# A change to a kernel

A Trainium2 kernel in raw Bass. Each change is traced through the code before it is run; then its result is given, and at the end why.

## The inputs

From the reference program:

~~~python
D_MODEL = 1024
BATCH = 1
SEQ = 512
DEPTH = 2
N_A_LAYERS = DEPTH // 2
N_B_LAYERS = DEPTH - N_A_LAYERS
SSM_EXPAND = 2
D_INNER = SSM_EXPAND * D_MODEL
SSM_HEAD_DIM = 64
SSM_HEADS = D_INNER // SSM_HEAD_DIM
SSM_GROUPS = 4
SSM_STATE = 128
CONV_WIDTH = 4
CHUNK = 256
CONV_DIM = D_INNER + 2 * SSM_GROUPS * SSM_STATE
SSM_IN_DIM = D_INNER + CONV_DIM + SSM_HEADS
MLA_HEADS = 16
QK_NOPE = 64
QK_ROPE = 32
V_HEAD = 64
Q_LORA = 384
KV_LORA = 256
ROPE_BASE = 10000.0
Q_BLOCK = 128
MLA_IN_DIM = Q_LORA + MLA_HEADS * V_HEAD
EPS = 1e-6
DEPTH_2 = 1
CHUNK_2 = 128
A_WIDTH = D_MODEL
A_HEADS = 8
A_HEAD_DIM = A_WIDTH // A_HEADS
B_WIDTH = D_MODEL
B_GROUPS = 16
B_GROUP_DIM = B_WIDTH // B_GROUPS
CONV_WIDTH_2 = 3
D_FF = ((8 * D_MODEL // 3 + 127) // 128) * 128
N_IN = 2 * A_WIDTH + 3 * B_WIDTH + 2 * D_MODEL
_drawn_inputs = setup_inputs
def setup_inputs(seed=0):
    out = dict(first_inputs(seed))
    for name, value in second_inputs(seed + 1).items():
        if name != "x":
            out[name + "_2"] = value
    return out
def setup_inputs(seed=0):
    import zlib
    import numpy as np
    out = dict(_drawn_inputs(seed))
    spreads = {}
    factors = {'g_pre': 3.906,
     'ssm_conv_b': 4.161,
     'ssm_g_out': 6.064,
     'kv_g_in': 8.0,
     'kv_g_latent': 8.0,
     'mla_g_q': 8.0,
     'g_final': 82.313,
     'sgu_norm_2': 100.375,
     'sgu_b_2': 92.041,
     'ffn2_norm_2': 20.116,
     'ssm_D': 2.926,
     'ffn1_norm_2': 8.0,
     'mix_norm_2': 3.879,
     'conv_w_2': 3.138,
     'w_proj_b_2': 3.172}
    for name, (base, spread) in spreads.items():
        noise = np.random.default_rng([zlib.crc32(name.encode()), seed]).standard_normal(out[name].shape)
        drawn = base * np.exp(spread * noise) if base else spread * noise
        out[name] = __import__('jax').numpy.asarray(drawn.astype(out[name].dtype))
    for name, factor in factors.items():
        out[name] = (out[name] * factor).astype(out[name].dtype)
    return out
~~~

## The kernel

This version passes the check below. Parts that the changes do not touch are left out, as marked.

~~~python
from contextlib import ExitStack
import numpy as np
import concourse.bass as bass
from concourse import mybir
F32 = mybir.dt.float32
F32R = mybir.dt.float32r
BF16 = mybir.dt.bfloat16
I32 = mybir.dt.int32
ACT = mybir.ActivationFunctionType
ALU = mybir.AluOpType
AX = mybir.AxisListType
D = 1024
S = 512
KT = D // 128
EPS = 1e-6
FT = 22
NR = 4
NS = 3
AHEAD = NS - 1
BIG = -3.0e38
SCALE = 96 ** -0.5
OFF = [0, 512, 896, 1152]
POFF = [0, 128, 384, 768]
TOFF = [0, 512, 1024, 896]
MLA_ORDER = [3, 4, 5, 6, 0, 1, 2, 7, 8, 9, 10]
VECS = [("g_pre0", 8), ("g_pre1", 8), ("conv_w", 96), ("conv_b", 24), ("ssm_D", 16), ("g_out", 16),
# ... lines 27 to 29 left out
def vec_columns():
    at, out = 0, {}
    for name, n in VECS:
        out[name] = (at, n)
        at += n
    return out, at
def conv_units(g):
    return [32 + g, 36 + g] + [16 + 4 * g + j for j in range(4)]
def pair_units():
    z, out = 0, []
    for g in range(4):
        rest = conv_units(g + 1) if g < 3 else []
        for j in range(4):
            mine = []
            for i in range(2):
                if rest and not (i == 1 and j % 2 == 1):
                    mine.append(rest.pop(0))
                else:
                    mine.append(z)
                    z += 1
            out.append(mine)
    return out
# ... lines 52 to 77 left out
def turn_pieces():
    rest, out = 2 * np.pi, []
    for _ in range(4):
        e = np.floor(np.log2(rest))
        c = np.floor(rest / 2.0 ** (e - 7)) * 2.0 ** (e - 7)
        out.append(float(c))
        rest -= c
    return out + [float(np.float32(rest))]
class Sem:
    def __init__(self, handle):
        self.handle = handle
        self.count = 0
class Queue:
    def __init__(self, sem):
        self.sem = sem
        self.steps = []
        self.met = {}
    def wait(self, *marks):
        for m in marks:
            if m is None:
                continue
            if isinstance(m, list):
                self.wait(*m)
                continue
            sem, value = m
            if self.met.get(sem, 0) < value:
                self.met[sem] = value
                self.steps.append(lambda e, s=sem.handle, v=value: e.wait_ge(s, v))
    def run(self, make, *marks, mark=True):
        self.wait(*marks)
        if not mark:
            self.steps.append(make)
            return None
        self.sem.count += 1
        self.steps.append(lambda e, s=self.sem.handle: make(e).then_inc(s, 1))
        return (self.sem, self.sem.count)
    def load(self, out, in_, sem, *marks):
        self.wait(*marks)
        sem.count += 16
        self.steps.append(lambda e: e.dma_start(out, in_).then_inc(sem.handle, 16))
        return (sem, sem.count)
    def now(self):
        return (self.sem, self.sem.count)
def build(nc, dr, out):
    top = ExitStack()
    with top:
        def sem(name):
            return Sem(top.enter_context(nc.semaphore(name)))
        def sb(name, shape, dt=F32, stack=top):
            return stack.enter_context(nc.sbuf_tensor(name, shape, dt))
        P = Queue(sem("s_pe"))
        A = Queue(sem("s_act"))
        V = Queue(sem("s_dve"))
        G = Queue(sem("s_pool"))
        L = Queue(sem("s_sp"))
        def mm(o, l, r, start, stop, *after, mark=False):
            return P.run(lambda e: e.matmul(o, l, r, start=start, stop=stop), *after, mark=mark)
        def flip(o, i, ident, *after, mark=False):
            return P.run(lambda e: e.transpose(o, i, ident), *after, mark=mark)
        def act(o, i, f, *after, **kw):
            return A.run(lambda e: e.activation(o, i, f, **kw), *after)
        def tt(o, a, b, op, *after):
            return V.run(lambda e: e.tensor_tensor(o, a, b, op), *after)
        def ts(o, a, s1, s2, op0, op1, *after):
            if s2 is None:
                return V.run(lambda e: e.tensor_scalar(o, a, s1, None, op0), *after)
            return V.run(lambda e: e.tensor_scalar(o, a, s1, s2, op0, op1), *after)
        def stt(o, a, s, b, op0, op1, *after):
            return V.run(lambda e: e.scalar_tensor_tensor(out=o, in0=a, scalar=s, in1=b, op0=op0, op1=op1), *after)
        def recip(o, a, *after):
            return V.run(lambda e: e.reciprocal(o, a), *after)
        def vcopy(o, a, *after):
            return V.run(lambda e: e.tensor_copy(o, a), *after)
# ... lines 151 to 153 left out
        XR = sb("XR", [128, KT, S], F32R)
        XL = sb("XL", [128, KT, S], F32R)
        H = sb("H", [128, KT, S])
        SQ = [sb(f"SQ{i}", [128, S]) for i in range(2)]
        DG = sb("DG", [128, 4, 128])
        ACC = sb("ACC", [128, S])
        TB = sb("TB", [128, S])
        RS = sb("RS", [128, S])
# ... lines 162 to 167 left out
        SV, SS, RN, RQ, RT, RP = [sb(n, [128, 4]) for n in ("SV", "SS", "RN", "RQ", "RT", "RP")]
        gain2 = sb("gain2", [128, KT])
        PB = [top.enter_context(nc.psum_tensor(f"pb{i}", [128, S], F32)) for i in range(8)]
        s_raw = [sem(f"s_raw{i}") for i in range(NR)]
        s_x = [sem(f"s_x{i}") for i in range(KT)]
        s_vec = sem("s_vec")
        s_misc = [sem(f"s_misc{i}") for i in range(4)]
        s_out = sem("s_out")
        def col(name, i=0):
            at = cols[name][0] + i
            return vec[:, at:at + 1]
# ... lines 179 to 182 left out
        def next_slot():
            todo = hooks[:]
            del hooks[:]
            for step in todo:
                step()
        def stream(i):
            for j in range(len(hi), min(i + AHEAD + 1, len(seq))):
                while asked[0] <= j:
                    fetch(asked[0])
                src = raw[j % NR][:, 0:width(j)]
                r, l = wr[j % NS][:, 0:width(j)], wl[j % NS][:, 0:width(j)]
                free = used[j - NS] if j >= NS else None
                hi.append(act(r, src, ACT.Copy, (s_raw[j % NR], 16 * (j // NR + 1)), free))
                next_slot()
                lo.append(tt(l, src, r.bitcast(F32), ALU.subtract, hi[j]))
            while asked[0] < min(i + AHEAD + 1 + NR, len(seq)):
                fetch(asked[0])
        def width(j):
            return dr[seq[j][0]][seq[j][1]].shape[1]
        def fetch(j):
            name, n = seq[j]
            free = [hi[j - NR], lo[j - NR]] if j >= NR else None
            L.load(raw[j % NR][:, 0:width(j)], dr[name][n], s_raw[j % NR], free)
            asked[0] += 1
        def take(name, n):
            i = len(used)
            assert seq[i] == (name, n), (seq[i], name, n)
            stream(i)
            P.wait(lo[i])
            return wr[i % NS], wl[i % NS]
        def done(mark):
            used.append(mark)
        bank_free = [None] * 8
        class Ring:
            def __init__(self, ids):
                self.ids, self.at = ids, 0
            def next(self):
                b = self.ids[self.at % len(self.ids)]
                self.at += 1
                return b
        def open_bank(b):
            P.wait(bank_free[b])
            return PB[b]
        def three(o, wr_, wl_, xr, xl, first, last, mark=False):
            mm(o, wr_, xr, first, False)
            mm(o, wr_, xl, False, False)
            return mm(o, wl_, xr, False, last, mark=mark)
        later = []
        tile_no = [0]
        def defer(task, tiles=1):
            later.append((tile_no[0] + tiles, task))
        def catch_up(due=None):
            for entry in [t for t in later if due is None or t[0] <= due]:
                if entry in later:
                    later.remove(entry)
                    entry[1]()
        def tile_of(ring, name, n, xr, xl, k=KT, ready=None):
            tile_no[0] += 1
            b = ring.next()
            o = open_bank(b)
            r, l = take(name, n)
            for t in range(k):
                if t == k - 1:
                    catch_up(tile_no[0])
                if ready:
                    P.wait(ready[t])
                c = slice(128 * t, 128 * t + 128)
                m = three(o[:, :], r[:, c], l[:, c], xr[:, t, :], xl[:, t, :], t == 0, t == k - 1, mark=t == k - 1)
            done(m)
            return b, o, m
        def split(r, l, src, gain, *after):
            if gain is None:
                a = act(r, src, ACT.Copy, *after)
                return tt(l, src, r.bitcast(F32), ALU.subtract, a, *after)
            a = act(r, src, ACT.Copy, *after, scale=gain)
            return stt(l, src, gain, r.bitcast(F32), ALU.mult, ALU.subtract, a, *after)
        sq_free = [None, None]
        sq_due = [False, False]
        sq_at, sq_ring = [0], [2]
        def sq_slot():
            i = sq_at[0] % sq_ring[0]
            sq_at[0] += 1
            if sq_due[i]:
                catch_up()
            assert not sq_due[i]
            sq_due[i] = True
            return i
        def token_sums(bank, at, tiles, marks):
            for i in range(4):
                for j, src in enumerate(tiles):
                    m = mm(PB[bank][:, at + i:at + i + 1], src[:, 128 * i:128 * i + 128], ones[:, 0:1], j == 0,
                           j == len(tiles) - 1, marks, mark=i == 3)
            return m
        def square_in(bank, src, j, tiles, *after):
            i = sq_slot()
            a = act(SQ[i][:, :], src, ACT.Square, sq_free[i], *after)
            got = [None]
            def task():
                if j == 0:
                    open_bank(bank)
                got[0] = sq_free[i] = token_sums(bank, 4 * j, [SQ[i]], [a])
                sq_due[i] = False
            defer(task, tiles)
            return got
        class Sums:
            def __init__(self, acc):
                self.acc, self.free, self.mark, self.held = acc, None, None, None
            def add(self, c, src, *after, gain=1.0):
                self.fold()
                if c == 0:
                    self.mark = act(self.acc[:, :], src, ACT.Square, self.free, *after, scale=gain)
                    return
                i = sq_slot()
                self.held = (i, act(SQ[i][:, :], src, ACT.Square, sq_free[i], *after, scale=gain))
            def fold(self):
                if self.held:
                    i, a = self.held
                    m = tt(self.acc[:, :], self.acc[:, :], SQ[i][:, :], ALU.add, a, self.mark)
                    sq_free[i] = self.mark = m
                    sq_due[i] = False
                    self.held = None
            def columns(self, bank, at):
                i, a = self.held
                self.held = None
                m = token_sums(bank, at, [self.acc, SQ[i]], [self.mark, a])
                self.free = sq_free[i] = m
                sq_due[i] = False
                return m
        S1, S2 = Sums(ACC), Sums(TB)
        def root(dst, src, n, *after):
            m = ts(SV[:, :], src, 1.0 / n, EPS, ALU.mult, ALU.add, V.now(), *after)
            m1 = act(SS[:, :], SV[:, :], ACT.Sqrt, m)
            m2 = recip(dst[:, :], SS[:, :], m1)
            m2 = stt(SS[:, :], dst[:, :], 1.0, dst[:, :], ALU.mult, ALU.mult, m2)
            m2 = stt(SS[:, :], SS[:, :], -0.5, SV[:, :], ALU.mult, ALU.mult, m2)
            return m, stt(dst[:, :], SS[:, :], 1.5, dst[:, :], ALU.add, ALU.mult, m2)
        dg = [None, False]
        def spread(bank, r4, mark, use, wait=1):
            if dg[1]:
                catch_up()
            assert not dg[1]
            across = r4[:, :].unsqueeze(2).to_broadcast([128, 4, 128])
            d = tt(DG[:, :, :], ident[:, :].unsqueeze(1).to_broadcast([128, 4, 128]), across, ALU.mult, mark, dg[0])
            dg[1] = True
            def task():
                b = bank() if callable(bank) else bank
                o = open_bank(b)
                dg[0] = mm(o[:, :], ones[:, :], DG[:, :, :].rearrange("p a b -> p (a b)"), True, True, d, mark=True)
                dg[1] = False
                bank_free[b] = use(o, dg[0])
            defer(task, wait)
        def norm_scale(bank, n, mark, r4, use, tiles=1, to=None, wait=1):
            if tiles > 1:
                got = PB[bank][:, 0:4 * tiles].rearrange("p (t i) -> p i t", i=4)
                bank_free[bank] = mark = V.run(lambda e: e.tensor_reduce(RP[:, :], got, AX.X, ALU.add), mark, V.now())
                _, r = root(r4, RP[:, :], n, mark)
            else:
                bank_free[bank], r = root(r4, PB[bank][:, 0:4], n, mark)
            spread(bank if to is None else to, r4, r, use, wait)
            return r
        by_token = [None]
        def residual_norm(tiles=1):
            got = [None]
            def use(o, m):
                got[0] = vcopy(RS[:, :], o[:, :], m, V.now())
                return got[0]
            def task():
                open_bank(3)
                by_token[0] = norm_scale(3, D, S1.columns(3, 0), RN, use)
            defer(task, tiles)
            return got
        ph = ExitStack()
        YN = sb("YN", [128, 16, S], F32, ph)
        SZ = [sb(f"SZ{i}", [128, S], F32, ph) for i in range(2)]
# ... lines 357 to 359 left out
        before = sb("before", [128, 128], F32, ph2)
# ... lines 361 to 373 left out
        for d in (32, 64, 96):
            gt = G.run(lambda e, d=d: e.affine_select(out=before[:, :], in_=before[:, :], compare_op=ALU.not_equal,
                                                      fill=1.0, base=-d, pattern=[[1, 128]], channel_multiplier=-1),
                       g0 if d == 32 else gt)
        G.run(lambda e: e.affine_select(out=mneg[:, :], in_=mneg[:, :], compare_op=ALU.is_ge, fill=BIG,
                                        base=0, pattern=[[-1, 128]], channel_multiplier=1))
# ... lines 380 to 385 left out
        fetch(0)
        xin = [(A if t % 2 == 0 else L).load(H[:, t, :], dr["x"][t], s_x[t]) for t in range(KT)]
        sq_free[0] = act(SQ[0][:, 0:1], ones[:, 0:1], ACT.Square, consts)
        stream(-AHEAD)
        A.wait(vecs)
        V.wait(vecs, consts)
        P.wait(consts)
        U = [sb(f"U{i}", [128, S + 3], F32, ph2) for i in range(2)]
        CV = [sb(f"CV{i}", [128, S], F32, ph2) for i in range(2)]
        XD = sb("XD", [128, 4, 4, 128], F32, ph2)
        BC = sb("BC", [128, 2, S], F32, ph2)
        CB = [sb(f"CB{i}", [128, 1280], F32, ph2) for i in range(2)]
        LL = [sb(f"LL{i}", [128, 2, 1664], F32, ph2) for i in range(2)]
        CH = sb("CH", [64, S], F32R, ph2)
        HQ = sb("HQ", [128, 128], F32R, ph2)
        DT, T1, T2, T3, CM = [sb(n, [128, 128], F32, ph2) for n in ("DT", "T1", "T2", "T3", "CM")]
        DTT = sb("DTT", [128, 4, 32], F32, ph2)
        NCT = sb("NCT", [128, 4, 32], F32, ph2)
        CMT = sb("CMT", [128, 4, 32], F32, ph2)
        negA = sb("negA", [128, 1], F32, ph2)
        prior = sb("prior", [128, 1], F32, ph2)
        pads = [V.run(lambda e, u=u: e.memset(u[:, 0:3], 0.0)) for u in U]
        xsp = [None] * KT
        for t in range(KT):
            xsp[t] = split(XR[:, t, :], XL[:, t, :], H[:, t, :], col("g_pre0", t), xin[t])
        stream(0)
        for t in range(KT):
            S1.add(t, H[:, t, :], xin[t])
        rs = residual_norm(2)
        ring = Ring([0, 1, 4, 5, 6])
        a2 = act(negA[:, :], col("A_log"), ACT.Exp)
        negm = ts(negA[:, :], negA[:, :], -1.0, None, ALU.mult, None, a2)
        first = [tile_of(ring, "ssm_in", 40, XR, XL, ready=xsp)]
        early = conv_units(0)
        while rs[0] is None:
            first.append(tile_of(ring, "ssm_in", early[len(first) - 1], XR, XL))
        assert len(first) <= 5
        b, o, m = first.pop(0)
        for q in range(4):
            r = slice(32 * q, 32 * q + 32)
            c = slice(128 * q, 128 * q + 128)
            mq = tt(DT[r, :], o[r, c], RS[r, c], ALU.mult, m, rs)
        bank_free[b] = mq
        m = ts(DT[:, :], DT[:, :], col("dt_bias"), None, ALU.add, None, mq)
        m = stt(T1[:, :], DT[:, :], -1.0, DT[:, :], ALU.mult, ALU.max, m)
        a = act(T1[:, :], T1[:, :], ACT.Exp, m, scale=-1.0)
        m = ts(T2[:, :], T1[:, :], 2.0, None, ALU.add, None, a)
        m = recip(T3[:, :], T2[:, :], m)
        m = tt(T1[:, :], T1[:, :], T3[:, :], ALU.mult, m)
        m = tt(T2[:, :], T1[:, :], T1[:, :], ALU.mult, m)
        m = ts(T3[:, :], T2[:, :], 1.0 / 17, None, ALU.mult, None, m)
        for k in range(7, 0, -1):
            m = stt(T3[:, :], T3[:, :], 1.0 / (2 * k + 1), T2[:, :], ALU.add, ALU.mult, m)
        m = stt(T3[:, :], T3[:, :], 1.0, T1[:, :], ALU.add, ALU.mult, m)
        m = ts(DT[:, :], DT[:, :], 0.0, None, ALU.max, None, m)
        dtm = stt(DT[:, :], T3[:, :], 2.0, DT[:, :], ALU.mult, ALU.add, m)
        m = ts(T1[:, :], DT[:, :], negA[:, 0:1], None, ALU.mult, None, negm, dtm)
        m = V.run(lambda e: e.memset(T2[:, :], 1.0), m)
        scan = V.run(lambda e: e.tensor_tensor_scan(CM[:, :], T2[:, :], T1[:, :], 0.0, ALU.mult, ALU.add), m)
        dtt, nct, chm = [None], [None], [None]
        def whole_sums():
# ... lines 447 to 449 left out
            bank_free[3] = m
            m = ts(CM[:, :], CM[:, :], prior[:, 0:1], None, ALU.add, None, m)
            a = act(HQ[:, :], CM[:, :], ACT.Copy, m)
            mlo = tt(T1[:, :], CM[:, :], HQ[:, :].bitcast(F32), ALU.subtract, a)
            for q in range(4):
                r = slice(32 * q, 32 * q + 32)
                c = slice(128 * q, 128 * q + 128)
                a = act(CH[0:32, c], HQ[r, :].bitcast(F32), ACT.Copy, a)
                mlo = vcopy(CH[32:64, c], T1[r, :], mlo)
            chm[0] = [a, mlo]
            def by_token():
                o = open_bank(3)
                flip(o[:, 0:128], DT[:, :], ident[:, :], dtm)
                mt = flip(o[:, 128:256], CM[:, :], ident[:, :], m, mark=True)
                dtt[0] = vcopy(DTT[:, :, :].rearrange("p a b -> p (a b)"), o[:, 0:128], mt)
                vcopy(CMT[:, :, :].rearrange("p a b -> p (a b)"), o[:, 128:256], mt)
                nct[0] = ts(NCT[:, :, :].rearrange("p a b -> p (a b)"), o[:, 128:256], -1.0, None, ALU.mult, None, mt)
                bank_free[3] = nct[0]
            defer(by_token)
        defer(whole_sums, 2)
        at_u = [0]
        cv_free = [None, None]
        u_free = [None, None]
        def conv(n, dst, ch, got, *after):
            b, o, m = first.pop(0) if first else tile_of(ring, "ssm_in", n, XR, XL)
            i = at_u[0] % 2
            at_u[0] += 1
            u, c = U[i], CV[i][:, :]
            m = tt(u[:, 3:3 + S], o[:, :], RS[:, :], ALU.mult, m, rs, pads[i], u_free[i])
            bank_free[b] = m
            m = ts(c, u[:, 0:S], col("conv_w", 4 * ch), col("conv_b", ch), ALU.mult, ALU.add, m, cv_free[i])
            for k in range(1, 4):
                m = stt(c, u[:, k:k + S], col("conv_w", 4 * ch + k), c, ALU.mult, ALU.add, m)
            u_free[i] = m
            def gate():
                cv_free[i] = act(dst, c, ACT.Silu, m, *after)
                got.append(cv_free[i])
            hooks.append(gate)
        tring = Ring([2, 7])
        bc_free, cb_free, cbm = None, [None, None], [None] * 4
        bcm = [[], [], [], []]
        xd_free = [None] * 4
        xdm = [[None] * 4 for _ in range(4)]
        xm = [[] for _ in range(16)]
        def mix_matrix(g, blocks):
            nonlocal bc_free
            for k in blocks:
                n = S - 128 * k
                b = tring.next()
                o = open_bank(b)
                bc_free = mm(o[:, 0:n], BC[:, 0, 128 * k:128 * k + 128], BC[:, 1, 128 * k:S], True, True, bcm[g],
                             mark=True)
                cbm[g] = tt(CB[g % 2][:, OFF[k]:OFF[k] + n], o[:, 0:n], tri[:, 0:n], ALU.mult, bc_free, cb_free[g % 2],
                            consts)
                bank_free[b] = cbm[g]
        def to_tokens(g, j):
            if dtt[0] is None:
                defer(lambda: to_tokens(g, j))
                return
            t = 4 * g + j
            b = tring.next()
            o = open_bank(b)
            for i in range(4):
                m = flip(o[:, 128 * i:128 * i + 128], YN[:, t, 128 * i:128 * i + 128], ident[:, :], xm[t], mark=i == 3)
            h = 2 * t
            scale = DTT[:, :, h:h + 2].unsqueeze(3).to_broadcast([128, 4, 2, 64])
            m = tt(XD[:, :, j, :].rearrange("p s (a d) -> p s a d", a=2),
                   o[:, :].rearrange("p (s a d) -> p s a d", s=4, a=2), scale, ALU.mult, m, xd_free[j], dtt)
            bank_free[b] = m
            xdm[g][j] = m
# ... lines 520 to 522 left out
        def unit(n):
            if n < 16:
                b, o, m = tile_of(ring, "ssm_in", n, XR, XL)
                i = n % 2
                assert yev[n] is not None
                m = tt(SZ[i][:, :], o[:, :], RS[:, :], ALU.mult, m, z_free[i])
                bank_free[b] = m
                a = act(SZ[i][:, :], SZ[i][:, :], ACT.Silu, m)
                yn = YN[:, n, :]
                def gate():
                    m = tt(yn, yn, SZ[i][:, :], ALU.mult, a, yev[n])
                    z_free[i] = m
                    st = square_in(3, yn, n % 4, 2, m)
                    if n % 4 == 3:
                        defer(lambda: norm_scale(3, 512, st, RN, use, tiles=4, to=tring.next, wait=2), 2)
                def use(o, m):
                    for t in range(n - 3, n + 1):
                        m = ynm[t] = stt(YN[:, t, :], YN[:, t, :], col("g_out", t), o[:, :], ALU.mult, ALU.mult, m)
                    return m
                hooks.append(gate)
            elif n < 32:
                g, j = (n - 16) // 4, n % 4
                conv(n, YN[:, n - 16, :], n - 16, xm[n - 16])
                defer(lambda: to_tokens(g, j), 2)
            else:
                g, j = n % 4, (n - 32) // 4
                conv(n, BC[:, j, :], n - 16, bcm[g], bc_free)
                if j == 1:
                    defer(lambda: mix_matrix(g, (0, 1)), 2 if g else 3)
                    defer(lambda: mix_matrix(g, (2, 3)), 3 if g else 4)
        for n in early:
            unit(n)
        ll_free = [None] * 2
        ring, cring = Ring([0, 1]), Ring([4, 5])
        units = pair_units()
        am = [None] * 32
        def decays(q):
            assert chm[0] and nct[0]
            P.wait(chm)
            for h in (2 * q, 2 * q + 1):
                w, free = LL[q % 2][:, h % 2, :], ll_free[q % 2]
                b = cring.next()
                o = open_bank(b)
                m = mm(o[:, :], pick[:, h:h + 1].to_broadcast([64, 128]), CH[:, :], True, True, mark=True)
                for k in range(4):
                    m1 = act(w[:, 512 * k:512 * k + 128], o[:, 128 * k:128 * k + 128], ACT.Relu, m, free, nct,
                             bias=CMT[:, k, h:h + 1], scale=-1.0)
                for k in range(3):
                    act(w[:, 512 * k + 128:512 * k + S - 128 * k], o[:, 128 * k + 128:S], ACT.Exp, m, free,
                        bias=NCT[:, k, h:h + 1])
                diag = w[:, 0:128]
                diag = bass.AP(diag.tensor, diag.offset, [diag.ap[0], [512, 4], [1, 128]])
                am[h] = bank_free[b] = act(diag, diag, ACT.Exp, m1, scale=-1.0)
        decays(0)
        for q in range(16):
# ... lines 578 to 586 left out
            for k in range(4):
                n = S - 128 * k
                w = LL[q % 2][:, :, 512 * k:512 * k + n]
                ready = tt(w, w, CB[g % 2][:, OFF[k]:OFF[k] + n].unsqueeze(1).to_broadcast([128, 2, n]), ALU.mult,
                           am[2 * q + 1], cbm[g])
            cb_free[g % 2] = ready
            unit(units[q][0])
            if q < 15:
# ... lines 595 to 598 left out
            for h in (2 * q, 2 * q + 1):
                p = h % 2
                for k in range(4):
                    m = mm(y[64 * p:64 * p + 64, 128 * k:S], XD[:, k, j, 64 * p:64 * p + 64],
                           LL[q % 2][:, p, 512 * k:512 * k + S - 128 * k], k == 0, k == 3, ready, xdm[g][j],
                           mark=k == 3)
            ll_free[q % 2] = m
            xd_free[j] = m
            yev[q] = stt(YN[:, q, :], YN[:, q, :], col("ssm_D", q), y[:, :], ALU.mult, ALU.add, m)
            bank_free[6] = yev[q]
        tring = Ring([2])
        unit(14)
        assert not any(sq_due[2:])
        fence = [P.now(), V.now(), A.now()]
        ph2.close()
        ph2 = ExitStack()
        YR = sb("YR", [128, 16, S], F32R, ph2)
        YL = sb("YL", [128, 16, S], F32R, ph2)
# ... lines 617 to 619 left out
        def ysplit(t):
            ysp[t] = split(YR[:, t, :], YL[:, t, :], YN[:, t, :], None, ynm[t])
        ysplit(0)
        ysplit(1)
        unit(15)
        def after_residual(c, m, gain):
            S1.add(c, H[:, c, :], m)
            return split(XR[:, c, :], XL[:, c, :], H[:, c, :], gain, m) if gain is not None else None
        banks = [4, 5, 6, 7]
        for k in range(8):
# ... lines 630 to 648 left out
        MAGIC = 12582912.0
# ... lines 650 to 675 left out
        ring = Ring([0, 1, 2])
# ... lines 677 to 693 left out
        CQ = sb("CQ", [128, 2, 3, S], F32R, ph)
        CK = sb("CK", [128, 2, 2, S], F32R, ph)
        SG = sb("SG", [128, 8, S], F32, ph)
        VT = sb("VT", [128, 4, 1024], F32, ph)
        QT = [sb(f"QT{i}", [96, S], F32, ph) for i in range(4)]
        KH = [sb(f"KH{i}", [96, S], F32, ph) for i in range(4)]
        PP = [sb(f"PP{i}", [128, 1280], F32, ph) for i in range(3)]
        PT = [sb(f"PT{i}", [128, 1280], F32, ph) for i in range(2)]
        TQ = sb("TQ", [128, S], F32, ph)
        RK = sb("RK", [128, S], F32, ph)
        Q2 = [sb(f"Q2{i}", [96, S], F32, ph) for i in range(2)]
        OT = sb("OT", [128, S], F32, ph)
        st4 = [sb(f"st4{i}", [128, 4, 4], F32, ph) for i in range(3)]
# ... lines 707 to 709 left out
        for k in range(4):
            r, l = take("kv_down", k)
            for t in (2 * k, 2 * k + 1):
                P.wait(xsp[t])
                for n in range(3):
                    if t == 0:
# ... lines 716 to 742 left out
            def use(o, m):
                rk[0] = vcopy(RK[:, :], o[:, :], m)
                return rk[0]
            def latent_norm():
                rt[0] = norm_scale(7, 256, st, RT, use, tiles=2)
# ... lines 748 to 751 left out
        ring = Ring([4, 5, 6, 0, 1])
# ... lines 753 to 764 left out
                def use(o, m):
                    tq[0] = tt(TQ[:, :], o[:, :], TB[:, :], ALU.mult, m, krm)
                    return tq[0]
# ... lines 768 to 783 left out
        ring = Ring([0, 1])
# ... lines 785 to 789 left out
        def project_q(pr, p):
            r, l = half
            h = 2 * pr + p
            b = ring.next()
            o = open_bank(b)
            for t in range(3):
                c = slice(384 * p + 128 * t, 384 * p + 128 * t + 128)
                m = three(o[:, :], r[:, c], l[:, c], CQ[:, 0, t, :], CQ[:, 1, t, :], t == 0, t == 2, mark=t == 2)
            if p == 1:
                done(m)
            qt = QT[h % 4]
            m1 = tt(Q2[p][64:96, :], o[96:128, :], TQ[96:128, :], ALU.mult, m, tq, q2_free[p], krm)
            m2 = tt(qt[:, :], o[0:96, :], TQ[0:96, :], ALU.mult, m, q_free[h % 4])
            bank_free[b] = m2
            qm[h] = tt(qt[64:96, :], qt[64:96, :], Q2[p][64:96, :], ALU.add, m1, m2)
            q2_free[p] = qm[h]
        def project_k(pr):
            r, l = half
            b = ring.next()
            o = open_bank(b)
            for t in range(2):
                c = slice(768 + 128 * t, 896 + 128 * t)
                m = three(o[:, :], r[:, c], l[:, c], CK[:, 0, t, :], CK[:, 1, t, :], t == 0, t == 1, mark=t == 1)
            for p in range(2):
                h = 2 * pr + p
                km[h] = tt(KH[h % 4][0:64, :], o[64 * p:64 * p + 64, :], RK[64 * p:64 * p + 64, :], ALU.mult, m, rk,
                           k_free[h % 4], krm)
            bank_free[b] = km[h]
        def project(pr, p):
            if p == 0:
                half[:] = take("qk", pr)
                project_q(pr, 0)
                project_k(pr)
            else:
                project_q(pr, 1)
        SB = [(3, 384), (4, 0), (3, 0), (2, 0)]
        em, pm = [None] * 16, [None] * 16
        lowest = [None]
        def scores(h):
            q, kh = QT[h % 4], KH[h % 4]
            pp, sm = PP[h % 3], st4[h % 3]
            P.wait(qm[h], km[h])
            sc = [None] * 4
            for i in (3, 2, 0, 1):
                b, at = SB[i]
                if at == 0:
                    open_bank(b)
                n = 128 * (i + 1)
                mm(PB[b][:, at:at + n], q[:, 128 * i:128 * i + 128], kh[:, 0:n], True, False)
                sc[i] = mm(PB[b][:, at + n - 128:at + n], identb[:, :], mneg[:, :], False, True, mark=True)
            q_free[h % 4] = sc[1]
            k_free[h % 4] = sc[1]
            for i in (3, 2, 0, 1):
                b, at = SB[i]
                n = 128 * (i + 1)
                m = V.run(lambda e, i=i, b=b, at=at, n=n: e.tensor_reduce(sm[:, 0, i:i + 1], PB[b][:, at:at + n], AX.X,
                                                                           ALU.max), sc[0] if b == 3 else sc[i],
                          pm[h - 3] if h >= 3 else None)
            lowest[0] = ts(sm[:, 1, :], sm[:, 0, :], -SCALE, None, ALU.mult, None, m, pp_free[h % 3])
        def exponents(h):
            pp, sm = PP[h % 3], st4[h % 3]
            m = lowest[0]
            for i in (3, 2, 0, 1):
                b, at = SB[i]
                n = 128 * (i + 1)
                a = act(pp[:, POFF[i]:POFF[i] + n], PB[b][:, at:at + n], ACT.Exp, m, pp_free[h % 3],
                        bias=sm[:, 1, i:i + 1], scale=SCALE, accum_out=sm[:, 2, i:i + 1])
                if (b, at) != (3, 0):
                    bank_free[b] = a
            em[h] = a
        def weigh(h):
            pp, sm = PP[h % 3], st4[h % 3]
            m = recip(sm[:, 3, :], sm[:, 2, :], em[h])
            for i in range(4):
                c = slice(POFF[i], POFF[i] + 128 * (i + 1))
                pm[h] = ts(pp[:, c], pp[:, c], sm[:, 3, i:i + 1], None, ALU.mult, None, m)
        def turn(h, b, at, k, mark):
            pp = PP[h % 3]
            for i in range(k, 4):
                m = flip(PB[b][:, at + 128 * (i - k):at + 128 * (i - k) + 128],
                         pp[:, POFF[i] + 128 * k:POFF[i] + 128 * k + 128], ident[:, :], mark=mark and i == 3)
            return m
        pte = [None] * 3
        def turned(h, b, c0, c1, m):
            pte[c0 // 512] = bank_free[b] = act(PT[h % 2][:, c0:c1], PB[b][:, 0:c1 - c0], ACT.Copy, m, pt_free[h % 2])
        def turn_most(h):
            P.wait(pm[h])
            open_bank(5)
            turned(h, 5, 0, 512, turn(h, 5, 0, 0, True))
            open_bank(6)
            turn(h, 6, 0, 1, False)
            turned(h, 6, 512, 1024, turn(h, 6, 384, 3, True))
        def turn_rest(h):
            open_bank(5)
            pp_free[h % 3] = turn(h, 5, 0, 2, True)
            turned(h, 5, 1024, 1280, pp_free[h % 3])
        def values(h):
            pt = PT[h % 2]
            e0, e1, e2 = pte
            if h % 2 == 0:
                open_bank(7)
            rows = slice(64 * (h % 2), 64 * (h % 2) + 64)
            for k, e in ((0, e0), (1, e1), (3, e1), (2, e2)):
                n = S - 128 * k
                m = mm(PB[7][rows, 128 * k:S], VT[:, k, 64 * h:64 * h + 64], pt[:, TOFF[k]:TOFF[k] + n], k == 0, k == 2,
                       e, mark=k == 2)
            pt_free[h % 2] = m
            if h % 2 == 1:
                j = h // 2
                m = tt(OT[:, :], PB[7][:, :], SG[:, j, :], ALU.mult, m, sgm, ot_free[0])
                bank_free[7] = m
                ot_free[0] = split(XR[:, j, :], XL[:, j, :], OT[:, :], None, m)
                xsp[j] = ot_free[0]
        project(0, 0)
        project(0, 1)
        for h in range(18):
            if h >= 2:
                turn_most(h - 2)
            if h < 16:
                scores(h)
            if h >= 2:
                turn_rest(h - 2)
            if h < 16:
                exponents(h)
            if 1 <= h <= 16:
                weigh(h - 1)
            if h < 14:
                project(h // 2 + 1, h % 2)
            if h >= 2:
                values(h - 2)
        ring = Ring([0, 1, 2, 4, 5, 6])
        at = cols["g_final"][0], cols["ffn1_norm"][0]
        gm = tt(gain2[:, :], vec[:, at[0]:at[0] + KT], vec[:, at[1]:at[1] + KT], ALU.mult)
        A.wait(gm)
        fin = []
        for n in range(8):
            b, o, m = tile_of(ring, "mla_out", n, XR, XL, ready=xsp)
            m = tt(H[:, n, :], H[:, n, :], o[:, :], ALU.add, m)
            bank_free[b] = m
            S1.add(n, H[:, n, :], m)
            S2.add(n, H[:, n, :], m, gain=col("g_final", n))
            fin.append(m)
        lastm = P.now()
        for n in range(8):
            xsp[n] = split(XR[:, n, :], XL[:, n, :], H[:, n, :], gain2[:, n:n + 1], fin[n], lastm if n == 0 else None)
        ph.close()
        rs = [None]
        def two_norms():
            open_bank(3)
            m = S1.columns(3, 0)
            m = S2.columns(3, 4)
            _, r1 = root(RN, PB[3][:, 0:4], D, m)
            m = tt(RP[:, :], RN[:, :], RN[:, :], ALU.mult, r1)
            m = tt(RP[:, :], RP[:, :], PB[3][:, 4:8], ALU.mult, m)
            bank_free[3] = m
            _, m = root(RQ, RP[:, :], D, m)
            both = tt(RQ[:, :], RQ[:, :], RN[:, :], ALU.mult, m)
            def use_both(o, m):
                rs[0] = vcopy(RS[:, :], o[:, :], m, V.now())
                spread(3, RN, r1, use_first)
                return rs[0]
            def use_first(o, m):
                for n in range(KT):
                    m = stt(H[:, n, :], H[:, n, :], col("g_final", n), o[:, :], ALU.mult, ALU.mult, m, xsp[n])
                return m
            spread(3, RQ, both, use_both)
        defer(two_norms, 2)
        def ffn(name, next_gain, rs):
            ph = ExitStack()
            HR = sb(name + "HR", [128, FT, S], F32R, ph)
            HL = sb(name + "HL", [128, FT, S], F32R, ph)
            GA = [sb(f"{name}GA{i}", [128, S], F32, ph) for i in range(2)]
            UP = [sb(f"{name}UP{i}", [128, S], F32, ph) for i in range(2)]
            fence = [P.now(), V.now(), A.now()]
            ring = Ring([0, 1, 2, 4, 5, 6, 7])
            up_free = [None, None]
            ga_free = [None, None]
# ... lines 967 to 969 left out
            for j in range(2 * FT):
                held.append(tile_of(ring, name + "_in", FT * (j % 2) + j // 2, XR, XL, ready=xsp))
                if j == 0:
                    V.wait(fence)
                    A.wait(fence)
                assert len(held) < 7
                while rs[0] is not None and held:
                    b, o, m = held.pop(0)
                    t, up = len(hsp), a is not None
                    i = t % 2
                    if not up:
                        m = tt(GA[i][:, :], o[:, :], RS[:, :], ALU.mult, m, rs, ga_free[i])
                        bank_free[b] = m
                        a = act(GA[i][:, :], GA[i][:, :], ACT.Silu, m)
                        continue
                    m = tt(UP[i][:, :], o[:, :], RS[:, :], ALU.mult, m, up_free[i])
                    bank_free[b] = m
                    m = tt(UP[i][:, :], UP[i][:, :], GA[i][:, :], ALU.mult, m, a)
                    ga_free[i] = m
                    up_free[i] = split(HR[:, t, :], HL[:, t, :], UP[i][:, :], None, m)
                    hsp.append(up_free[i])
                    a = None
            assert len(hsp) == FT
            for c in range(KT):
                b = ring.next()
                o = open_bank(b)
                for n in range(3):
                    r, l = take(name + "_out", 3 * c + n)
                    for k in range(8 if n < 2 else 6):
                        t = 8 * n + k
                        P.wait(hsp[t])
                        s = slice(128 * k, 128 * k + 128)
                        m = three(o[:, :], r[:, s], l[:, s], HR[:, t, :], HL[:, t, :], t == 0, t == FT - 1, mark=True)
                    done(m)
                m = stt(H[:, c, :], o[:, :], 0.5, H[:, c, :], ALU.mult, ALU.add, m)
                bank_free[b] = m
                xsp[c] = after_residual(c, m, next_gain(c))
# ... lines 1007 to 1010 left out
        YA = sb("YA", [128, 2, 8, S], F32R, ph)
        ph2 = ExitStack()
        VG = sb("VG", [128, 4, 1024], F32, ph2)
        UG = sb("UG", [128, 8, S], F32, ph2)
        BB = sb("BB", [128, 1024], F32, ph2)
        WS = sb("WS", [128, 8, 128], F32, ph2)
# ... lines 1017 to 1022 left out
        ring = Ring([0, 1, 2])
        for hf in range(2):
            banks = [4, 5, 6, 7]
            for k in range(4):
                r, l = take("mix_v", 4 * hf + k)
                for t in (2 * k, 2 * k + 1):
                    c = slice(512 * (t % 2), 512 * (t % 2) + 512)
                    if t == 6:
                        catch_up()
                    P.wait(xsp[t])
                    for i in range(4):
                        if t == 0:
# ... lines 1035 to 1053 left out
        _, m = root(RT, vr[:, :], D, m)
# ... lines 1055 to 1088 left out
        YB = sb("YB", [128, 2, 8, S], F32R, ph)
        MG = sb("MG", [128, 2, 8, S], F32R, ph)
        C1 = TB
        TP = [sb(f"TP{i}", [128, S + 2], F32, ph) for i in range(2)]
        CW = [sb("CW", [128, S], F32, ph), ACC]
# ... lines 1094 to 1098 left out
        ring = Ring([0, 1, 2, 4, 5, 6, 7])
# ... lines 1100 to 1151 left out
        def finish(o, m):
            for n in range(KT):
                r = stt(H[:, n, :], H[:, n, :], col("final_norm", n), o[:, :], ALU.mult, ALU.mult, m)
                stored.append(L.load(out[n], H[:, n, :], s_out, r))
            return r
# ... lines 1157 to 1164 left out
        def _(e):
            for step in L.steps:
                step(e)
        @block.scalar
        def _(e):
            for step in A.steps:
                step(e)
        @block.vector
        def _(e):
            for step in V.steps:
                step(e)
        @block.gpsimd
        def _(e):
            for step in G.steps:
                step(e)
        @block.tensor
        def _(e):
            for step in P.steps:
                step(e)
def lhs_tiles(w, cols):
    k = w.shape[0] // 128
    w = w[:, cols].reshape(k, 128, -1, 128)
    return np.ascontiguousarray(w.transpose(2, 1, 0, 3)).reshape(w.shape[2], 128, k * 128)
def rows_of(w, width):
    k = w.shape[0] // 256
    w = w.reshape(k, 2, 128, w.shape[1] // width, width)
    return np.ascontiguousarray(w.transpose(3, 0, 2, 1, 4)).reshape(-1, 128, 2 * width)
def lay_out(inputs):
# ... lines 1193 to 1195 left out
    dtc = np.tile(np.arange(5120, 5152), 4)
# ... lines 1197 to 1212 left out
    f["mla_out"] = lhs_tiles(z["mla_w_out"][0], np.arange(1024))
# ... lines 1214 to 1226 left out
    def fold(a):
        return a.reshape(-1, 128).T
    freq = np.arange(16, dtype=np.float32) * np.float32(2)
    inv = np.tile(np.float32(10000.0) ** (-freq / np.float32(32)), 8)
    sign = np.tile(np.repeat(np.float32([-1.0, 1.0]), 16), 4)
    parts = {
# ... lines 1233 to 1240 left out
        "dt_bias": np.tile(z["ssm_dt_bias"][0], 4)[:, None], "A_log": np.tile(z["ssm_A_log"][0], 4)[:, None],
# ... lines 1242 to 1245 left out
def program(nc, f):
    dr = {}
    for n, a in f.items():
        dt = I32 if n == "positions" else F32
        dr[n] = nc.dram_tensor("in_" + n, a.shape, dt, kind="ExternalInput").ap()
    out = nc.dram_tensor("out_0", (8, 128, 512), F32, kind="ExternalOutput").ap()
    for n in ("ffn1_out", "ffn2_out"):
        dr[n] = Units(dr[n])
    dr["sgu_b"] = dr["sgu_b"].to_broadcast([128, 1024])
    build(nc, dr, out)
class Units:
    def __init__(self, ap):
        self.ap = ap
    def __getitem__(self, n):
        return self.ap[n // 3][:, 1024 * (n % 3):min(1024 * (n % 3) + 1024, 2816)]
def kernel(**inputs):
    import concourse.bacc as _bacc
    from concourse.bass_utils import run_bass_kernel_spmd as _run
    f = lay_out(inputs)
    nc = _bacc.Bacc("TRN2", target_bir_lowering=False, num_devices=1)
    program(nc, f)
    r = _run(nc, [{"in_" + n: a for n, a in f.items()}], core_ids=[0])
    got = r.results[0]["out_0"]
    return np.ascontiguousarray(got.reshape(1024, 512).T).reshape(1, 512, 1024)
~~~

## The check

Each version is built for the chip and then run in the instruction-level simulator with its race detector on. The run must end, and the outputs must be finite and agree with the reference within bounds. A version can fail by a data race, a semaphore race, a deadlock, NaN or inf, wrong values, a read of memory that it has not written, or a refusal by the build. The simulator fills memory that was never written with NaN and refuses most reads of bytes that still belong to an earlier tile.

## Change 1, to the kernel above

~~~diff
--- before.py
+++ after.py
@@ -236,7 +236,7 @@
                 if entry in later:
                     later.remove(entry)
                     entry[1]()
-        def tile_of(ring, name, n, xr, xl, k=KT, ready=None):
+        def tile_of(ring, name, n, xr, xl, k=KT, ready=None, marks=None):
             tile_no[0] += 1
             b = ring.next()
             o = open_bank(b)
@@ -247,7 +247,10 @@
                 if ready:
                     P.wait(ready[t])
                 c = slice(128 * t, 128 * t + 128)
-                m = three(o[:, :], r[:, c], l[:, c], xr[:, t, :], xl[:, t, :], t == 0, t == k - 1, mark=t == k - 1)
+                m = three(o[:, :], r[:, c], l[:, c], xr[:, t, :], xl[:, t, :], t == 0, t == k - 1,
+                          mark=t == k - 1 or marks is not None)
+                if marks is not None:
+                    marks.append(m)
             done(m)
             return b, o, m
         def split(r, l, src, gain, *after):
@@ -311,11 +314,13 @@
         S1, S2 = Sums(ACC), Sums(TB)
         def root(dst, src, n, *after):
             m = ts(SV[:, :], src, 1.0 / n, EPS, ALU.mult, ALU.add, V.now(), *after)
-            m1 = act(SS[:, :], SV[:, :], ACT.Sqrt, m)
-            m2 = recip(dst[:, :], SS[:, :], m1)
-            m2 = stt(SS[:, :], dst[:, :], 1.0, dst[:, :], ALU.mult, ALU.mult, m2)
-            m2 = stt(SS[:, :], SS[:, :], -0.5, SV[:, :], ALU.mult, ALU.mult, m2)
-            return m, stt(dst[:, :], SS[:, :], 1.5, dst[:, :], ALU.add, ALU.mult, m2)
+            m2 = ts(SS[:, :].bitcast(I32), SV[:, :].bitcast(I32), 1, None, ALU.logical_shift_right, None, m)
+            m2 = ts(dst[:, :].bitcast(I32), SS[:, :].bitcast(I32), -1.0, float(0x5F3759DF), ALU.mult, ALU.add, m2)
+            for _ in range(4):
+                m2 = stt(SS[:, :], dst[:, :], 1.0, dst[:, :], ALU.mult, ALU.mult, m2)
+                m2 = stt(SS[:, :], SS[:, :], -0.5, SV[:, :], ALU.mult, ALU.mult, m2)
+                m2 = stt(dst[:, :], SS[:, :], 1.5, dst[:, :], ALU.add, ALU.mult, m2)
+            return m, m2
         dg = [None, False]
         def spread(bank, r4, mark, use, wait=1):
             if dg[1]:
@@ -412,7 +417,7 @@
         for t in range(KT):
             S1.add(t, H[:, t, :], xin[t])
         rs = residual_norm(2)
-        ring = Ring([0, 1, 4, 5, 6])
+        ring = Ring([0, 1, 4, 5, 6, 7])
         a2 = act(negA[:, :], col("A_log"), ACT.Exp)
         negm = ts(negA[:, :], negA[:, :], -1.0, None, ALU.mult, None, a2)
         first = [tile_of(ring, "ssm_in", 40, XR, XL, ready=xsp)]
@@ -485,7 +490,7 @@
                 cv_free[i] = act(dst, c, ACT.Silu, m, *after)
                 got.append(cv_free[i])
             hooks.append(gate)
-        tring = Ring([2, 7])
+        tring = Ring([2, 3])
         bc_free, cb_free, cbm = None, [None, None], [None] * 4
         bcm = [[], [], [], []]
         xd_free = [None] * 4
@@ -543,17 +548,18 @@
             elif n < 32:
                 g, j = (n - 16) // 4, n % 4
                 conv(n, YN[:, n - 16, :], n - 16, xm[n - 16])
-                defer(lambda: to_tokens(g, j), 2)
+                defer(lambda: to_tokens(g, j), 2 if g else 4)
             else:
                 g, j = n % 4, (n - 32) // 4
                 conv(n, BC[:, j, :], n - 16, bcm[g], bc_free)
                 if j == 1:
-                    defer(lambda: mix_matrix(g, (0, 1)), 2 if g else 3)
-                    defer(lambda: mix_matrix(g, (2, 3)), 3 if g else 4)
+                    defer(lambda: mix_matrix(g, (0, 1)), 2)
+                    defer(lambda: mix_matrix(g, (2,)), 3)
+                    defer(lambda: mix_matrix(g, (3,)), 4 if g else 3)
         for n in early:
             unit(n)
         ll_free = [None] * 2
-        ring, cring = Ring([0, 1]), Ring([4, 5])
+        ring, cring, tring = Ring([0, 1]), Ring([4, 5]), Ring([2, 7])
         units = pair_units()
         am = [None] * 32
         def decays(q):
@@ -857,12 +863,15 @@
                 if (b, at) != (3, 0):
                     bank_free[b] = a
             em[h] = a
+        over = [None]
+        def total(h):
+            over[0] = recip(st4[h % 3][:, 3, :], st4[h % 3][:, 2, :], em[h])
         def weigh(h):
             pp, sm = PP[h % 3], st4[h % 3]
-            m = recip(sm[:, 3, :], sm[:, 2, :], em[h])
+            m = over[0]
             for i in range(4):
                 c = slice(POFF[i], POFF[i] + 128 * (i + 1))
-                pm[h] = ts(pp[:, c], pp[:, c], sm[:, 3, i:i + 1], None, ALU.mult, None, m)
+                pm[h] = act(pp[:, c], pp[:, c], ACT.Copy, m, scale=sm[:, 3, i:i + 1])
         def turn(h, b, at, k, mark):
             pp = PP[h % 3]
             for i in range(k, 4):
@@ -903,16 +912,18 @@
         project(0, 0)
         project(0, 1)
         for h in range(18):
+            if 1 <= h <= 16:
+                total(h - 1)
             if h >= 2:
                 turn_most(h - 2)
             if h < 16:
                 scores(h)
             if h >= 2:
                 turn_rest(h - 2)
+            if 1 <= h <= 16:
+                weigh(h - 1)
             if h < 16:
                 exponents(h)
-            if 1 <= h <= 16:
-                weigh(h - 1)
             if h < 14:
                 project(h // 2 + 1, h % 2)
             if h >= 2:
@@ -923,15 +934,15 @@
         A.wait(gm)
         fin = []
         for n in range(8):
-            b, o, m = tile_of(ring, "mla_out", n, XR, XL, ready=xsp)
+            read = []
+            b, o, m = tile_of(ring, "mla_out", n, XR, XL, ready=xsp, marks=read)
             m = tt(H[:, n, :], H[:, n, :], o[:, :], ALU.add, m)
             bank_free[b] = m
             S1.add(n, H[:, n, :], m)
             S2.add(n, H[:, n, :], m, gain=col("g_final", n))
             fin.append(m)
-        lastm = P.now()
         for n in range(8):
-            xsp[n] = split(XR[:, n, :], XL[:, n, :], H[:, n, :], gain2[:, n:n + 1], fin[n], lastm if n == 0 else None)
+            xsp[n] = split(XR[:, n, :], XL[:, n, :], H[:, n, :], gain2[:, n:n + 1], fin[n], read[n])
         ph.close()
         rs = [None]
         def two_norms():
~~~

### Trace

1. Hunks in order.
   - `tile_of` gains `marks` and can mark every k step on the P semaphore.
   - `root` replaces ACT Sqrt plus recip with a shift and affine guess on int32 views of `SS`, `SV`, `dst`, then four Newton rounds on V.
   - The startup `ring` gains bank 7, and the startup `tring` becomes [2, 3].
   - `to_tokens` for g=0 is due after 4 tiles instead of 2. `mix_matrix` splits into (0,1), (2,), (3,) with new distances. `tring` becomes [2, 7] after `early`.
   - `total(h)` takes the recip (`st4[..][:,3]`) to the top of the loop. `weigh` moves to ACT and runs before `exponents`.
   - `mla_out` collects `read`, and `split` waits on `read[n]` in place of `lastm`.

2. `root`, values. `SV` = mean + 1e-6 is positive. The shift is a raw-bit op with both sides I32, on SBUF [128,4]. The next op computes `-1.0*i + 0x5F3759DF` in fp32 and stores int32. The Trainium skill says integer operands are exact only below 2^24, so does rounding spoil the guess? At about 1.6e9 it costs some tens to a hundred low mantissa units, a relative error near 1e-5 on a guess already off by about 3%. Newton gives roughly 3e-2, 2e-3, 5e-6, then fp32 rounding. The form is `(-0.5*y*y*SV + 1.5)*y`, which is correct. Four rounds suffice.

3. `root`, ordering. `m` waits on `V.now()`, so earlier V readers of `SS`, `SV` and `dst` are finished, and each following op waits on the previous mark, as same-engine read-after-write requires. `dst` is written before it is read. The removed block took a wait on ACT with it: recip waited on ACT mark `m1`, which implied all earlier ACT work. Could an ACT read of `RN`, or of a tile overwritten afterwards, lose its order? For `residual_norm`, `S1.columns` makes P wait on `self.mark` and on the held act `a`, and V waits on that P mark, so earlier ACT work up to the last square is covered. For the group norm, `square_in` gives `token_sums` the mark `[a]`, so the in-place write of `YN` follows the ACT square. `use_first` waits on `xsp[n]`, whose stt waited for the ACT split. ACT uses of `RT` are left out. The printed users keep explicit chains.

4. Startup tiles. `residual_norm(2)` is due at tile 2, its spread at tile 3, so `first` holds 3 tiles in banks 0, 1, 4. After the dt tile is popped, `whole_sums` is due at 5. `unit(32)` and `unit(36)` pop the other two. The latter defers mix(0,1) to 5, mix(2) to 6 and mix(3) to 6. Units 16, 17, 18, 19 are tiles 4, 5, 6, 7 in banks 5, 6, 7, 0.

5. Is `bcm[0]` complete at tile 5? Both conv gates are in `hooks`. `stream` in tile 4 handles one new j and calls `next_slot()`, which emits both. Mix (0,1) in tile 5 therefore sees two marks.

6. Bank 3 sharing. Tile 5 runs `whole_sums` (bank 3, `bank_free[3] = m`), then mix k=0 in bank 2 and k=1 in bank 3, which waits on `bank_free[3]`. Tile 6 runs mix k=2 in bank 2, k=3 in bank 3, then `by_token`, with `open_bank(3)` waiting on `cbm[0]`. Each printed task opens the bank and sets its free mark before returning, so none interleave. The opening lines of `whole_sums` are left out. The long-lived occupant is `square_in(3, ...)`, which opens at j == 0 and fills columns over several tasks. It first starts in `unit(n<16)`, after `tring` is `Ring([2, 7])`, and the closures read the rebound name. Bank 3 is not shared there.

7. Bank 7 handover. Its startup tile is tile 6 (unit 18), drained by `conv` with `bank_free[7] = m` before any `tring` use. `Ring([0, 1])` starts at bank 0, whose tile 7 is drained likewise. Banks 4 and 5 for `cring` were tiles 3 and 4, both drained, and bank 6 was tile 5, drained too.

8. Late `to_tokens`. Units 16 to 19 give dues 8, 9, 10, 11. Does q=0 see its mark in `xdm`? `unit(units[0][0])` is tile 8 and precedes the y matmuls, so `to_tokens(0,0)` has run. Due 9 is caught at tile 9, before the y matmuls of q=1. If 595 to 598 hold the second unit, q=2 starts at tile 12, past dues 10 and 11. `decays(0)` asserts `chm` and `nct`: set at tiles 5 and 6, before the loop. In P order, the flip of `YN[:, 0]` precedes the y matmuls, and `yev[0]` waits on those.

9. `BC` and `CB`. `conv` for `BC` passes `bc_free` at call time, so the last mix must be emitted before the next group's unit 32+g. g=0: mix(3) at tile 6, unit 33 at tile 8. g=1: unit 37 at tile 9, mix(3) due 13, unit 34 about tile 16. g=2 repeats with the same gap. `CB[g % 2]` waits on `cb_free`, read when the task runs. `cbm[g]` ends as the k=3 mark on V, which covers earlier blocks.

10. Attention, h=0, 1, 3, 16. At h=1 `total(0)` waits on `em[0]`, then `weigh(0)` on ACT waits on `over[0]`. At h=2 `turn_most(0)` waits on `pm[0]`, now an ACT mark. `act` Copy with a [128,1] scale is the form `split` already uses. Does `total(3)` overwrite `st4[0][:,3]` while ACT still reads it for head 0? It waits on `em[3]`, queued on ACT after `weigh(0)`, and ScalarE is strict FIFO with completion counted. `exponents(3)` overwrites `sm[:,2]`: it waits on `lowest`, later on V than `total(0)`. `PP[0]` is rewritten only after `pp_free[0]`. At h=16 `total(15)` and `weigh(15)` run, and h=17 turns head 15.

11. Cycle check for that loop. ACT `weigh(h-1)` needs V recip, which needs `em[h-1]`, earlier on ACT. V reductions need `scores(h)` on P, whose preceding `turn_most(h-2)` needs `pm[h-2]` from the previous trip. Every edge points back.

12. `mla_out`. `read` is rebound per tile, so after the loop it holds tile 7's eight marks. `read[n]` follows the third matmul of k=n, the last reader of `XR[:, n]`, with the last reader of `XL[:, n]` just before it. The skill states MATMULs complete in program order. Also, the first split is behind `S2.add(7)` on ACT, which waits on `fin[7]`, which waits on tile 7's end. The extra P marks shift counts only through `sem.count`.

13. Weighing. No fault was found. The riskiest new access is bank 3 serving `tring` beside `whole_sums` and `by_token`, closed by `P.wait(bank_free[b])` and the switch to `Ring([2, 7])` before `square_in` begins. Residual doubt lies in the dropped ACT wait in `root` against unseen lines, and in acceptance of the int32 immediates. The forecast is a pass.

Verdict before the run: it passes the check (chance of passing: 86 in 100).

### Result

The version passed the check.

## Why change 1 passed

A near version read memory that it had not written, or went out of bounds:

~~~text
RuntimeError: Attempt to read data for sbuf tensor CB0 (id: 49) accessed memory that's uninitialized
~~~

From that version to this one:

~~~diff
--- before.py
+++ after.py
@@ -554,8 +554,7 @@
                 conv(n, BC[:, j, :], n - 16, bcm[g], bc_free)
                 if j == 1:
-                    wait = 2 if g else 3
-                    defer(lambda: mix_matrix(g, (0, 1)), wait)
-                    defer(lambda: mix_matrix(g, (2,)), wait + 1)
-                    defer(lambda: mix_matrix(g, (3,)), wait + 2)
+                    defer(lambda: mix_matrix(g, (0, 1)), 2)
+                    defer(lambda: mix_matrix(g, (2,)), 3)
+                    defer(lambda: mix_matrix(g, (3,)), 4 if g else 3)
         for n in early:
             unit(n)
~~~

The easiest break is the first read of `CB[0]`. Three startup tiles exist when `unit(36)` defers its tasks, so `tile_no` is 3. With `4 if g else 3` for `mix_matrix(g, (3,))`, and 2 and 3 for the others, the dues are 5, 6 and 6. Units 16 to 19 are tiles 4 to 7. All four blocks are therefore emitted on V by tile 6, before trip q=0 emits `ready = tt(w, w, CB[g % 2][...] ...)`, which stands ahead of `unit(units[q][0])`, tile 8.

The near version used `wait = 3` for g=0, giving dues 6, 7 and 8. Block k=3, columns 1152 to 1279 of `CB0`, would be written only inside tile 8. The multiply was already queued with `cbm[0]` holding the k=2 mark, so no wait covered k=3. The message names `CB0` as uninitialized, and the k=3 block is the likely part.

For g=1, `unit(37)` is tile 9 and the last block is due at 13; q=4 reads `CB[1]` after tile 15. The deciding rule comes from the code: `wait` accepts whatever mark exists at emission, and a later deferred write is not covered.

On a chip. No chip run of this version is shown, and a pass in the simulator leaves that open.

The trace in hindsight. Steps 4 and 9 hold the deciding numbers, "mix(3) to 6" and "unit 33 at tile 8", but step 9 uses them for `BC` and for the reuse of `CB[g % 2]`. It never asks whether all of `CB[0]` is written before q=0 reads it. Step 8 asks exactly that of `xdm`, and step 13 names bank 3 as the riskiest access, so the near version's fault is not addressed. Steps 3, 6 and 8 lean partly on left-out lines: the users of `RT`, the opening of `whole_sums`, and the second unit of each trip. The result settles, for the checker, the doubts in step 13 about the dropped ACT wait and the int32 immediates.

To carry over. When deferred producers are split or delayed by tile counts, compute each due tile for the first group and compare it with the tile at which the first consumer is emitted, since a mark list or mark variable read too early silently omits the missing piece.
